# A change to a kernel

A Trainium2 kernel in Tile. Each change is traced through the code before it is run; then its result is given, and at the end why.

## The inputs

From the reference program:

~~~python
D_MODEL = 1024
BATCH = 1
SEQ = 512
DEPTH = 2
CHUNK = 64
HEAD_DIM = 64
N_MIX_HEADS = D_MODEL // HEAD_DIM
MEM_HEADS = 4
SELF_HEADS = N_MIX_HEADS - MEM_HEADS
SWA_KV_HEADS = 3
SWA_GROUP = SELF_HEADS // SWA_KV_HEADS
WINDOW = 128
WINDOW_CHUNKS = WINDOW // CHUNK
ROT_DIM = HEAD_DIM // 4
ROT_HALF = ROT_DIM // 2
ROPE_THETA = 500000.0
FOX_BLOCK = 128
MEM_LEN = 256
D_FF = ((8 * D_MODEL // 3 + 127) // 128) * 128
N_EXPERTS = 8
TOP_K = 2
EXPERT_BLOCK = 128
LN_EPS = 1e-5
NEG = -1e30
ATTN_SCALE = HEAD_DIM ** -0.5
DN_ALPHA = (2.0 * DEPTH) ** 0.25
DN_BETA = (8.0 * DEPTH) ** -0.25
N_SWA_LAYERS = (DEPTH + 1) // 2
N_FOX_LAYERS = DEPTH // 2
SWA_IN = (SELF_HEADS + 2 * SWA_KV_HEADS + MEM_HEADS) * HEAD_DIM
FOX_IN = (3 * SELF_HEADS + MEM_HEADS) * HEAD_DIM + SELF_HEADS
kernel_name = "hybrid_swa_fox_memxattn_deepnorm_moe"
_drawn_inputs = setup_inputs
def setup_inputs(seed: int = 0) -> dict:
    key = jax.random.key(seed)
    ks = jax.random.split(key, 20)
    nrm = jax.random.normal
    f32 = jnp.float32
    x = nrm(ks[0], (BATCH, SEQ, D_MODEL), f32)
    mem = nrm(ks[1], (BATCH, MEM_LEN, D_MODEL), f32)
    offset = jax.random.randint(ks[2], (BATCH, 1), 0, 1 << 16, dtype=jnp.int32)
    positions = offset + jnp.arange(SEQ, dtype=jnp.int32)[None, :]
    sd = D_MODEL ** -0.5
    sf = D_FF ** -0.5
    return {
        "x": x,
        "mem": mem,
        "positions": positions,
        "w_in_swa": nrm(ks[3], (N_SWA_LAYERS, D_MODEL, SWA_IN), f32) * sd,
        "attn_sinks": nrm(ks[4], (N_SWA_LAYERS, SELF_HEADS), f32) * 0.5,
        "w_in_fox": nrm(ks[5], (N_FOX_LAYERS, D_MODEL, FOX_IN), f32) * sd,
        "b_forget": jax.random.uniform(ks[6], (N_FOX_LAYERS, SELF_HEADS), f32, 1.0, 4.0),
        "w_mem_kv": nrm(ks[7], (DEPTH, D_MODEL, 2 * MEM_HEADS * HEAD_DIM), f32) * sd,
        "w_out": nrm(ks[8], (DEPTH, D_MODEL, D_MODEL), f32) * sd * DN_BETA,
        "ln_attn_g": 1.0 + 0.02 * nrm(ks[9], (DEPTH, D_MODEL), f32),
        "ln_attn_b": 0.02 * nrm(ks[10], (DEPTH, D_MODEL), f32),
        "w_ffn_in": nrm(ks[11], (N_SWA_LAYERS, D_MODEL, 2 * D_FF), f32) * sd,
        "w_ffn_out": nrm(ks[12], (N_SWA_LAYERS, D_FF, D_MODEL), f32) * sf * DN_BETA,
        "w_router": nrm(ks[13], (N_FOX_LAYERS, D_MODEL, N_EXPERTS), f32) * sd,
        "b_router": 0.01 * nrm(ks[14], (N_FOX_LAYERS, N_EXPERTS), f32),
        "w_exp_in": nrm(ks[15], (N_FOX_LAYERS, N_EXPERTS, D_MODEL, 2 * D_FF), f32) * sd,
        "w_exp_out": nrm(ks[16], (N_FOX_LAYERS, N_EXPERTS, D_FF, D_MODEL), f32) * sf * DN_BETA,
        "ln_ffn_g": 1.0 + 0.02 * nrm(ks[17], (DEPTH, D_MODEL), f32),
        "ln_ffn_b": 0.02 * nrm(ks[18], (DEPTH, D_MODEL), f32),
    }
def setup_inputs(seed=0):
    import zlib
    import numpy as np
    out = dict(_drawn_inputs(seed))
    spreads = {}
    factors = {'attn_sinks': 39.954, 'b_router': 3.446}
    for name, (base, spread) in spreads.items():
        noise = np.random.default_rng([zlib.crc32(name.encode()), seed]).standard_normal(out[name].shape)
        drawn = base * np.exp(spread * noise) if base else spread * noise
        out[name] = __import__('jax').numpy.asarray(drawn.astype(out[name].dtype))
    for name, factor in factors.items():
        out[name] = (out[name] * factor).astype(out[name].dtype)
    return out
~~~

## The kernel

This version passes the check below. Parts that the changes do not touch are left out, as marked.

~~~python
import math
from contextlib import ExitStack
import concourse.bass as bass
import concourse.tile as tile
from concourse import mybir
from concourse._compat import with_exitstack
FT = mybir.dt.float32
BF = mybir.dt.bfloat16
FH = mybir.dt.float16
I32 = mybir.dt.int32
AF = mybir.ActivationFunctionType
OP = mybir.AluOpType
AX = mybir.AxisListType
PSUM = bass.MemoryType.PSUM
D = 1024
S = 512
NT = S // 128
KD = D // 128
FF = 2816
KF = FF // 128
HD = 64
NH = 12
MH = 4
ML = 256
NEXP = 8
ALPHA = 4.0 ** 0.25
EPS = 1e-5
NEG = -1e30
INV_FREQ = [1.0, 0.1939227432012558, 0.03760603070259094, 0.007292664609849453,
            0.0014142135623842478, 0.00027424818836152554, 5.3182957344688475e-05, 1.0313385246263351e-05]
TWO_PI = 2.0 * math.pi
C1 = 6.28125
C2 = 1015.0 / 524288.0
C3 = TWO_PI - C1 - C2
PI_F = 3.1415925
MAGIC = 12582912.0
SW = 256.0
SX = 4.0
SM = 16.0
SA = 16.0
SQ = 8.0
SV = 8.0
SP = 4096.0
SG = 32768.0
DS = 1.0 / (SX * SW)
CS = HD ** -0.5 / (SQ * SQ)
CHUNK = 2096
PIECE = 1048
CAP = [156, 128, 148, 130, 140, 136, 168, 128]
TURN = [0, 6, 2, 5, 3, 4, 1, 7]
NDEEP = 4
LAST = NEXP - 1
CMAX = max(CAP)
FAR = 4096.0
NRAW = 3
PN = 2
KEEP = 1
PRE = 4
LDV = 2
NQK = 3
ORDS, ORDX = "WFSOTMLN", "wFSTMNLO"
SWAF = "k0+20 k1+21 k2+22 k3+23 00 10 01 11 02 12 - 03 13 - o o o o o"
FOXC = "vv vv q k hh h h - hh h h - hh h h - h h h h h h h h - - o o o oo -"
# ... lines 64 to 69 stand in the diff
GROUPS = ((0, 1024), (1024, 1024), (2048, 768))
class Weights:
    only = 0
    def __init__(self, nc, raw, hl):
        self.nc, self.raw, self.hl = nc, raw, hl
        self.first, self.chunks = [0], []
        self.dma, self.cut, self.hcut, self.hpos = 0, 0, 0, 0
        self.wait = []
        self.done = 0
        self.deep, self.more = None, 0
        self.from_ = 1 << 30
        self.piece = PIECE
        self.shut = True
    def widen(self, pool, n):
        self.deep, self.more = pool, n
    def add(self, *parts):
        for src, n in parts:
            assert n <= CHUNK
            self.chunks.append([src, n, None, None])
        self.first.append(len(self.chunks))
        return len(self.first) - 2
    def load(self):
        while self.dma < len(self.chunks):
            i = self.dma - self.from_
            if i >= 0 and self.shut:
                return
            pool, back = self.raw, NRAW
            if i >= NRAW:
                if self.deep is None:
                    return
                ring = NRAW + self.more
                pool = self.raw if i % ring < NRAW else self.deep
                back = ring
            if self.dma >= self.cut + back:
                return
            c = self.chunks[self.dma]
            t = c[2] = pool.tile([128, CHUNK], FT, name="raw", bufs=NRAW if pool is self.raw else self.more)
            src = c[0]() if callable(c[0]) else c[0]
            self.nc.sync.dma_start(split_like(t[:, :c[1]], src), src)
            self.dma += 1
            if self.only == self.dma:
                return
    def load_n(self, n):
        self.only = self.dma + n
        self.load()
        self.only = 0
    def upper(self, force):
        if self.hcut >= len(self.chunks):
            return False
        c = self.chunks[self.hcut]
        if c[3] is None:
            if self.hcut - NHL >= self.done:
                assert not force
                return False
            c[3] = [self.hl.tile([128, CHUNK], FH, name=n) for n in ("wh", "wl")]
        if c[2] is None:
            self.load()
            if c[2] is None:
                assert not force
                return False
        t, (h, l) = c[2], c[3]
        p, e = self.hpos, min(self.hpos + self.piece, c[1])
        self.nc.scalar.activation(h[:, p:e], t[:, p:e], AF.Copy, scale=SW)
        self.wait.append((t[:, p:e], h[:, p:e], l[:, p:e], e == c[1]))
        self.hpos = e
        if e == c[1]:
            self.hcut, self.hpos = self.hcut + 1, 0
        return True
    def lower(self):
        src, h, l, end = self.wait.pop(0)
        self.nc.vector.scalar_tensor_tensor(l, src, SW, h, op0=OP.mult, op1=OP.subtract)
        if end:
            self.cut += 1
            self.load()
    def tick(self, n=1, force=False):
        for _ in range(n):
            new = self.upper(force)
            if self.wait and (len(self.wait) > LAG or not new):
                self.lower()
    def need(self, i):
# ... lines 150 to 182 left out
def trunk_kernel(ctx, tc, x, mem, positions, w_in_swa, attn_sinks, w_in_fox, b_forget, w_mem_kv, w_out,
# ... lines 184 to 187 left out
    rawp = ctx.enter_context(tc.tile_pool(name="rawp", bufs=NRAW))
# ... lines 189 to 193 left out
    ps = ctx.enter_context(tc.tile_pool(name="ps", bufs=1, space=PSUM))
    ctx.enter_context(tc.manual_schedule())
    def bank(name="A"):
        return ps.tile([128, 512], FT, name="bk", tag="A", bufs=4)
    def bank2():
        return ps.tile([128, 2, 512], FT, name="bk2", tag="S", bufs=2)
# ... lines 200 to 321 left out
        R["before"] = base.tile([128, 128], BF, name="before")
        nc.vector.tensor_scalar(R["before"], jp, 0.0, None, op0=OP.is_gt)
# ... lines 324 to 334 left out
    def transposed(src, dst, t, before=lambda q: None):
# ... lines 336 to 453 left out
    def att_trans(it):
# ... lines 455 to 459 left out
        for j0 in range(0, nh * nkb, 4):
            n = min(4, nh * nkb - j0)
            b = bank().rearrange("p (k n) -> p k n", n=128)
            for j in range(n):
                hh, kb = divmod(j0 + j, nkb)
                nc.tensor.transpose(b[:, j, :], it["P"][:, hh, kb * 128:(kb + 1) * 128], identf)
            o = (slice(None), slice(j0, j0 + n))
# ... lines 467 to 486 left out
    class Att:
# ... lines 488 to 491 left out
        def step(self, it=None, fill=()):
# ... lines 493 to 506 left out
            if b:
                todo["T"] = lambda: lows.extend(att_trans(b))
# ... lines 509 to 1007 left out
    crow, room, full, spare, turn, first, before, ones, wr, br = [
        R[n] for n in ("crow", "room", "full", "spare", "turn", "first", "before", "ones", "wr", "br")]
# ... lines 1010 to 1047 left out
    def turn1(t):
        pT[t] = op.tile([128, 2, KD, 128], FH, name="P", bufs=3)
        transposed(xtok[:, t, :], (pT[t][:, 0], pT[t][:, 1]), 0, lambda q: pair(t, q))
# ... lines 1051 to 1070 left out
                                 start=i == 0, stop=i == t)
        c = slice(t0, t1)
        cross(posm[:, c], posm[:, c],
              pb[:, 32 + t0 * NEXP:32 + t1 * NEXP].rearrange("p (t e) -> p t e", e=NEXP), OP.add)
    def first_list(t0, t1):
        n = t1 - t0
        own = small.tile([128, NT, NEXP], FT, name="own")[:, :n]
        cross(own, posm[:, t0:t1], oh0[:, None, :].to_broadcast([128, n, NEXP]), OP.mult)
        nc.vector.tensor_reduce(pos0[:, t0:t1], own, axis=AX.X, op=OP.add)
        for t in range(t0, t1):
            nc.vector.tensor_scalar(oh_[0][:, t, :CAP[0]], iota_c[:, :CAP[0]], pos0[:, t:t + 1], None, op0=OP.is_equal)
    C0 = CAP[0]
    CM = min(C0, 128)
    xe_out = []
    def choose(js, ts):
        for j in js:
            i, k = divmod(j, KD)
            for t in ts:
                v = rows_of(i, t)[:, k // 4, k % 4 * 128:k % 4 * 128 + 128]
                o = xe_out[i][:, k // 4, k % 4 * CM:k % 4 * CM + CM]
                nc.tensor.matmul(o, v, oh_[0][:, t, :CM], start=k % 4 == 0 and t == 0, stop=t == NT - 1,
                                 skip_group_check=True)
                if C0 > CM:
                    o = xe_out[2][:, j * (C0 - CM):(j + 1) * (C0 - CM)]
                    nc.tensor.matmul(o, v, oh_[0][:, t, CM:C0], start=j == 0 and t == 0, stop=t == NT - 1,
                                     skip_group_check=True)
    def chosen_to(XA, i, parts, f):
        for q in parts:
            if q < 2:
                o, v = XA[i][:, 4 * q:4 * q + 4, :CM], xe_out[i][:, q, :4 * CM]
            elif C0 > CM:
                n = KD * (C0 - CM)
                o, v = XA[i][:, :, CM:C0], xe_out[2][:, i * n:i * n + n]
            else:
                continue
            f(o, v.rearrange("p (k c) -> p k c", k=o.shape[1]))
    oh_ = []
    def aside(t, h, k):
        if (t, h, k) == (2, 0, 3):
            route(0)
        if (t, h, k) == (3, 0, 3):
            route(1)
            ranks(0, 2, *rank_tmp())
        if (t, h, k) == (3, 0, 5):
            turn1(2)
        if (t, h, k) == (3, 1, 3):
            route(2)
            ranks(2, 3, *rank_tmp())
        if (t, h, k) == (3, 1, 11):
            oh_.append(op.tile([128, NT, CMAX], FH, name="PTh", bufs=2))
            pb3 = bank()
            choice(pb3)
            places_of(0, 3, pb3)
        if (t, h, k) == (3, 1, 15):
            xe_out.extend([bank2(), bank2(), bank()])
    def fox_all():
        yield from mem_items(Qm, KM1, VM1, op, 6)
        for p in range(4):
            yield from fox_items(p)
        for pair in zip(fox_items(4), fox_items(5)):
            yield from pair
        yield from (None,) * 3
    def fox_fills(n):
        for ch in n:
            if ch == "v":
                yield v_fill(vs.pop(0))
            if ch == "h":
                p, h, w = order.pop(0)
                yield qk_fill(p, w, 256 * h, 256 * h + 256)
            if ch in "qk":
                for h in range(2):
                    order.remove((0, h, int(ch == "k")))
                yield qk_fill(0, int(ch == "k"))
            if ch == "o":
                yield lambda: out_half(u_o1, mixT, gb1, *out_left.pop(0), turn1, aside)
    out_left = [(t, h) for t in range(NT) for h in range(2)]
    gb1 = ln_load(op, ln_attn_g[1], ln_attn_b[1])
    order = [(p, h, w) for p in range(4) for h in range(2) for w in (1, 0)]
    order += [(p, h, w) for h in range(2) for p in (4, 5) for w in (1, 0)]
    for it, n in zip(fox_all(), FOXC.split(), strict=True):
# ... lines 1151 to 1164 stand in the diff
    for i in range(NT):
        nc.tensor.matmul(pb[:, 64:64 + NEXP], ones, selb[:, i, :], start=i == 0, stop=i == NT - 1)
    choose(range(2 * KD), [NT - 1])
    fo.close()
    mix1.close()
    cx.close()
    deepx, dp = phase("rawd")
    W.widen(dp, NDEEP)
    W.load_n(PRE)
    mex, me = phase("moe")
    def small_t(name, shape, dt=FT):
        return me.tile(shape, dt, name=name)
    g4 = small_t("g4", V4)
    posS = small_t("posS", V3)
    XE = {}
    def blocks(s):
        return [(r, min(128, CAP[s] - r)) for r in range(0, CAP[s], 128)]
    def places(pool, col, c):
        oh = pool.tile([128, NT, CMAX], FH, name="oh", bufs=2)
        for t in range(NT):
            nc.vector.tensor_scalar(oh[:, t, :c], iota_c[:, :c], col(t), None, op0=OP.is_equal)
        return oh
    def fetch(pool, oh, n, rows_too=True):
        b = bank()
        idx = pool.tile([128, 2], I32, name="idx", bufs=2)
        to = pool.tile([128, 2], I32, name="to", bufs=2)
        rows = []
        for r, m in n:
            i = r // 128
            for t in range(NT):
                nc.tensor.matmul(b[:m, 2 * i:2 * i + 2], oh[:, t, r:r + m], tid[:, t, :], start=t == 0,
                                 stop=t == NT - 1)
        for r, m in n:
            i = r // 128
            if not rows_too:
                break
            nc.vector.tensor_copy(idx[:m, i:i + 1], b[:m, 2 * i:2 * i + 1])
            g = pool.tile([128, D], FT, name=f"xg{i}")
            nc.gpsimd.indirect_dma_start(out=g[:m, :], out_offset=None, in_=x2d,
                                         in_offset=bass.IndirectOffsetOnAxis(ap=idx[:m, i:i + 1], axis=0))
            rows.append(g)
        sums_at(pool, b, n, to)
        return rows, b, idx, to
    def sums_at(pool, b, n, to):
        w = pool.tile([128, 2], FT, name="tow", bufs=2)
        for r, m in n:
            i = r // 128
            nc.vector.scalar_tensor_tensor(w[:m, i:i + 1], b[:m, 2 * i + 1:2 * i + 2], 1.0, spare[:m, i:i + 1],
                                           op0=OP.subtract, op1=OP.mult)
            nc.vector.tensor_add(to[:m, i:i + 1], w[:m, i:i + 1], b[:m, 2 * i:2 * i + 1])
    def add_rows(y, to, i, m):
        nc.gpsimd.indirect_dma_start(out=total, out_offset=bass.IndirectOffsetOnAxis(ap=to[:m, i:i + 1], axis=0),
                                     in_=y[:m, :], in_offset=None, compute_op=OP.add)
    def flip(rows, n, xe):
        for (r, m), g in zip(n, rows):
            for q in range(2):
                b = bank().rearrange("p (k n) -> p k n", n=128)
                for k in range(4):
                    nc.tensor.transpose(b[:, k, :m], g[:m, (4 * q + k) * 128:(4 * q + k + 1) * 128],
                                        identf[:m, :m])
                o = (slice(None), slice(4 * q, 4 * q + 4), slice(r, r + m))
                high(xe[0][o], b[:, :, :m], SX)
                low(xe[1][o], b[:, :, :m], SX, xe[0][o])
    def gate_pair(pool, C, w, xe, act, i, tick, nj=2):
        wh, wl = w
        b = bank2()
        for jj in range(nj):
            f = slice(jj * 128, jj * 128 + 128)
            for s in range(2):
                for k in range(KD):
                    mm3(b[:, jj, s * C:s * C + C], wh[:, s, k, f], wl[:, s, k, f], xe[0][:, k, :C], xe[1][:, k, :C],
                        k == 0, k == KD - 1)
                tick()
        b = b[:, :nj]
        sa = pool.tile([128, 4, CMAX], FT, name="sa", bufs=nj)[:, :nj]
        j = slice(nj * i, nj * i + nj)
        def first():
            nc.scalar.activation(sa[:, :, :C], b[:, :, :C], AF.Silu, scale=DS)
        def second():
            nc.vector.scalar_tensor_tensor(sa[:, :, :C], b[:, :, C:2 * C], DS * SA, sa[:, :, :C], op0=OP.mult,
                                           op1=OP.mult)
        def third():
            high(act[0][:, j, :C], sa[:, :, :C])
        def fourth():
            low(act[1][:, j, :C], sa[:, :, :C], 1.0, act[0][:, j, :C])
        return first, second, third, fourth
    def down_group(C, w, act, acc, k0, kn, tick):
        wh, wl = w
        for d in range(4):
            f = slice(d * 128, d * 128 + 128)
            o = acc[d // 2][:, (d % 2) * C:(d % 2) * C + C]
            for k in range(kn):
                kk = k0 + k
                first = kk == 0 and d % 2 == 0
                lastk = kk == KF - 1
                nc.tensor.matmul(o, wh[:, k, f], act[0][:, kk, :C], start=first, stop=False, skip_group_check=True)
                nc.tensor.matmul(o, wh[:, k, f], act[1][:, kk, :C], start=False, stop=False, skip_group_check=True)
                nc.tensor.matmul(o, wl[:, k, f], act[0][:, kk, :C], start=False, stop=lastk, skip_group_check=True)
            tick()
    def blocks_of(C, u, n, c0, nb, xe, b, tick, passes=(0, 1, 2)):
        for kk in range(0, KD, 2):
            a = W.first[u] + kk // 2
            wh = W.need_high(a) if 2 not in passes else W.need(a)[0]
            wl = None if 2 not in passes else W.need(a)[1]
            for f in range(nb):
                o = b[:, f // 2, (f % 2) * C:(f % 2) * C + C]
                for k in (kk, kk + 1):
                    c = (k - kk) * n + c0 + f * 128
                    for p in passes:
                        w = (wl if p == 2 else wh)[:, c:c + 128]
                        nc.tensor.matmul(o, w, xe[p == 1][:, k, :C], start=p == 0 and k == 0 and f % 2 == 0,
                                         stop=p == 2 and k == KD - 1, skip_group_check=True)
            if nb == 4 or kk % 4:
                tick()
            if c0 + nb * 128 == n and 2 in passes:
                W.free(u, kk // 2 + 1)
    def quad(C, b, up, sa, act, j0, nb):
        v = b[:, :nb // 2, :2 * C].rearrange("p a (f c) -> p a f c", c=C)
        sv = sa[:, :nb, :C].rearrange("p (a f) c -> p a f c", f=2)
        j = slice(j0, j0 + nb)
        if not up:
            return [lambda: nc.scalar.activation(sv, v, AF.Silu, scale=DS)]
        return [lambda: nc.vector.scalar_tensor_tensor(sv, v, DS * SA, sv, op0=OP.mult, op1=OP.mult),
                lambda: high(act[0][:, j, :C], sa[:, :nb, :C]),
                lambda: nc.gpsimd.tensor_sub(act[1][:, j, :C], sa[:, :nb, :C], act[0][:, j, :C])]
    def down_wide(C, u, act, acc, k0, kn, tick):
        wh, wl = unit(u, D)
        for j in range(0, kn, 2):
            for d in range(KD):
                c = slice(d * 128, d * 128 + 128)
                o = acc[d // 2][:, (d % 2) * C:(d % 2) * C + C]
                for k in (j, j + 1):
                    kk = k0 + k
                    first = kk == 0 and d % 2 == 0
                    nc.tensor.matmul(o, wh[:, k, c], act[0][:, kk, :C], start=first, stop=False, skip_group_check=True)
                    nc.tensor.matmul(o, wh[:, k, c], act[1][:, kk, :C], start=False, stop=False, skip_group_check=True)
                    nc.tensor.matmul(o, wl[:, k, c], act[0][:, kk, :C], start=False, stop=kk == KF - 1,
                                     skip_group_check=True)
                if d % 4 == 3:
                    tick()
            if j + 2 < kn:
                W.free(u, j // 2 + 1)
    def rows_out(s, C, acc, g, to):
        yt = mx.tile([128, KD, CMAX], FT, name="yt")
        def lift(q):
            nc.scalar.activation(yt[:, 2 * q:2 * q + 2, :C], acc[q][:, :2 * C].rearrange("p (d c) -> p d c", c=C),
                                 AF.Copy, scale=1.0 / (SA * SW * SG))
        def turn_back(r, m, h, yr):
            i, c = r // 128, slice(512 * h, 512 * h + 512)
            b = bank()
            for d in range(4):
                nc.tensor.transpose(b[:m, d * 128:(d + 1) * 128], yt[:, 4 * h + d, r:r + m], identf)
            nc.scalar.activation(yr[:m, c], b[:m, :], AF.Identity, scale=g[:m, i:i + 1])
            if s == LAST - 1:
# ... lines 1319 to 1325 stand in the diff
        return steps
    def join(x, m, c, b, g, st):
        nc.vector.scalar_tensor_tensor(x[:m, c], b[:m, :], g, x[:m, c], op0=OP.mult, op1=OP.add)
        nc.vector.bn_stats(st, x[:m, c])
    def down_direct(C, w, act, acc, k0, kn, tick, cols=((0, 512),), between=None):
        wh, wl = w
        for c0, c1 in cols:
            o, c = (acc[0][:C, c0:c1] if len(acc) == 1 else acc[c0 // 256][:C, :256]), slice(c0, c1)
            for k in range(kn):
                kk = k0 + k
                a, b = act[0][:, kk, :C], act[1][:, kk, :C]
                nc.tensor.matmul(o, a, wh[:, k, c], start=kk == 0, stop=False, skip_group_check=True)
                nc.tensor.matmul(o, a, wl[:, k, c], start=False, stop=False, skip_group_check=True)
                nc.tensor.matmul(o, b, wh[:, k, c], start=False, stop=kk == KF - 1, skip_group_check=True)
                if k % 2:
                    tick()
            if between:
                between(c0, c1)
    def down_rows(pool, C, n, acc, put):
        yt = pool.tile([128, 4, CMAX], FT, name="yt")
        for q in range(2):
            nc.scalar.activation(yt[:, 2 * q:2 * q + 2, :C],
                                 acc[q][:, :2 * C].rearrange("p (d c) -> p d c", c=C), AF.Copy, scale=1.0 / (SA * SW))
        def later():
            for r, m in n:
                b = bank()
                for d in range(4):
                    nc.tensor.transpose(b[:m, d * 128:(d + 1) * 128], yt[:, d, r:r + m], identf)
                put(r, m, b)
        return later
    V2 = [128, NEXP, NEXP]
    a2, b2, c2 = small_t("a2", V2), small_t("b2", V2), small_t("c2", V2)
    cnt, key, slot, cntS, nits, cum8 = [small_t(n, [128, NEXP]) for n in ("cnt", "key", "slot", "cntS", "nits", "cum8")]
    ose = small_t("ose", V2)
    more = small_t("more", [128, NEXP, NT])
    toti = small_t("toti", [128, 1], I32)
    def look(o, m, v, tmp):
        cross(tmp, m, v[:, None, :].to_broadcast(V2), OP.mult)
        nc.vector.tensor_reduce(o, tmp, axis=AX.X, op=OP.add)
    top = small_t("top", [128, NEXP])
    over = small_t("over", [128, NEXP, NT])
    tot = small_t("tot", [128, 1])
    def beyond():
        nc.vector.max(out=top, in_=key)
        cross(over, top[:, :, None].to_broadcast([128, NEXP, NT]), full, OP.is_gt)
        nc.vector.tensor_reduce(tot, over.rearrange("p a b -> p (a b)"), axis=AX.X, op=OP.add)
        nc.vector.tensor_copy(toti, tot)
    def order_of():
        nc.vector.scalar_tensor_tensor(key, oh0, FAR * NEXP, first, op0=OP.mult, op1=OP.add)
        nc.vector.scalar_tensor_tensor(key, pb[:, 64:64 + NEXP], float(NEXP), key, op0=OP.mult, op1=OP.add)
        nc.vector.tensor_copy(cnt, pb[:, 64:64 + NEXP])
        cross(a2, key[:, None, :].to_broadcast(V2), key[:, :, None].to_broadcast(V2), OP.is_gt)
        nc.vector.tensor_reduce(slot, a2, axis=AX.X, op=OP.add)
        cross(ose, slot[:, None, :].to_broadcast(V2), turn[:, :, None].to_broadcast(V2), OP.is_equal)
        look(cntS, ose, cnt, b2)
        cross(more, cntS[:, :, None].to_broadcast([128, NEXP, NT]), room, OP.is_gt)
    def lower(o, v):
        nc.vector.tensor_scalar(o, v, SX, None, op0=OP.mult)
    XE[0] = XA
    chosen_to(XA, 0, range(3), lambda o, v: high(o, v, SX))
    chosen_to(XA, 1, range(2), lower)
    chosen_to(XA, 1, range(2, 3), lambda o, v: high(o, v, SX))
    xTx.close()
    eidf = small_t("eidf", [128, NEXP])
    eid = small_t("eid", [128, NEXP], I32)
    sel = [small_t("sel1", V3), small_t("sel2", V3)]
    t3 = small_t("t3", V3)
    pr = small_t("pr", [128, 8, NT])
    gt = small_t("gt", [128, 6, NT])
    gateE = small_t("gateE", V3)
    gateS = small_t("gateS", V3)
    parts = small_t("parts", [128, NT, NEXP, 3], FH)
    def chosen(o, i, v):
        cross(t3, sel[i], v, OP.mult)
        nc.vector.tensor_reduce(o, t3, axis=AX.X, op=OP.add)
    def lists():
        look(eidf, ose, iota8, a2)
        nc.vector.tensor_copy(eid, eidf)
        cross(g4, ose[:, None, :, :].to_broadcast(V4), posm[:, :, None, :].to_broadcast(V4), OP.mult)
        nc.vector.tensor_reduce(posS, g4, axis=AX.X, op=OP.add)
# ... lines 1406 to 1449 left out
    pend, calm = [], []
    def late_work():
        while pend:
            pend.pop(0)()
    def tick():
        if pend:
            pend.pop(0)()
        if calm:
            next(chores, None)
        W.tick(1 if W.hcut >= W.done + LEAD else 2)
    X = {}
    st6 = small_t("st6", [128, 2, 12])
    st7 = small_t("st7", [128, 24])
    def own_gates(s, oh, b):
        g = me.tile([128, 2], FT, name="gown", bufs=2)
        for r, m in blocks(s):
            i = r // 128
            o = b[:m, 8 + 3 * i:11 + 3 * i]
            for t in range(NT):
                nc.tensor.matmul(o, oh[:, t, r:r + m], parts[:, t, s, :], start=t == 0, stop=t == NT - 1)
        for r, m in blocks(s):
            i = r // 128
            o = b[:m, 8 + 3 * i:11 + 3 * i]
            nc.vector.tensor_reduce(g[:m, i:i + 1], o, axis=AX.X, op=OP.add)
        return g
    def residual(s, rows):
        X[s] = [me.tile([128, D], FT, name="x6"), rows[1]] if len(rows) > 1 else [rows[0]]
        for (r, m), x, o in zip(blocks(s), X[s], rows):
            nc.scalar.activation(x[:m, :], o[:m, :], AF.Copy, scale=ALPHA)
    def sums_of(s, idx):
        for i, (r, m) in enumerate(blocks(s)):
            nc.gpsimd.indirect_dma_start(out=X[s][i][:m, :], out_offset=None, in_=total,
                                         in_offset=bass.IndirectOffsetOnAxis(ap=idx[:m, i:i + 1], axis=0),
                                         compute_op=OP.add)
    def rows_done(s, i, st, to):
        m = blocks(s)[i][1]
        norm_rows(X[s][i][:m, :], st[:m, :], 1.0, gbx, m)
        nc.gpsimd.indirect_dma_start(out=out[0], out_offset=bass.IndirectOffsetOnAxis(ap=to[:m, i:i + 1], axis=0),
                                     in_=X[s][i][:m, :], in_offset=None, bounds_check=S - 1, oob_is_err=False)
    def token_sums(t):
        nc.gpsimd.dma_start(xtok[:, t, :], total[t * 128:(t + 1) * 128, :], accum_op=OP.add)
    mvs = small_t("mvs", [128, NT, 2])
    lnw = small_t("lnw4", [128, 4, NT])
    def stats(t):
        st = small.tile([128, 12], FT, name="st")
        for h in range(2):
            nc.vector.bn_stats(st[:, 6 * h:6 * h + 6], xtok[:, t, 512 * h:512 * h + 512])
        nc.vector.bn_aggr(mvs[:, t, :], st)
    def norm_out(t, gb):
        centred(xtok[:, t, :], mvs[:, t, 0:1], lnw[:, 3, t:t + 1], gb, 128)
        nc.scalar.dma_start(out[0, t * 128:(t + 1) * 128, :], xtok[:, t, :])
    jobs = {}
    def at(s, i, f):
        jobs.setdefault((s, i), []).append(f)
    L6 = LAST - 1
    at(L6 - 1, 9, lambda: residual(L6, rows))
    at(L6, 5, lambda: sums_of(L6, at_[L6][0]))
    for t in range(NT):
        at(L6, 5, lambda t=t: token_sums(t))
        at(L6, 7 if t < 2 else 8, lambda t=t: stats(t))
        at(L6, 10 + t, lambda t=t: norm_out(t, gbx))
    at(L6, 9, lambda: inverse(lnw, mvs[:, :, 1], 1.0))
    at(L6, 9, lambda: residual(LAST, rows))
    for i in range(len(blocks(L6))):
        at(LAST, 11 + i, lambda i=i: rows_done(L6, i, st6[:, i, :], at_[L6][1]))
    g7 = small_t("g7", [128, 1])
    at(LAST, 2, lambda: nc.vector.tensor_scalar(g7[:CAP[LAST]], G[LAST][:CAP[LAST], 0:1],
                                              1.0 / (SA * SW * SG), None, op0=OP.mult))
    at(LAST, 4, lambda: sums_of(LAST, at_[LAST][0]))
    at_, G = {}, {}
    yl = xtok[:, 0, :]
    for s in range(NEXP):
        C = CAP[s]
        act = [mx.tile([128, KF, CMAX], FH, name=f"act{i}", bufs=1) for i in range(2)]
        halves_of = [(u_ei[s][2 * g + up], n, c, min(4, (n - c) // 128), up, (c0 + c) // 128)
                     for g, (c0, n) in enumerate(GROUPS) for up in range(2) for c in range(0, n, 512)]
        sas = {}
        for i, (u, n, c, nb, up, j0) in enumerate(halves_of):
            if not up:
                sas[j0] = mx.tile([128, 4, CMAX], FT, name="sa", bufs=2)
            if (s, i) == (0, 0):
                ahead = [bank2(), bank2()]
                for v, b in zip(halves_of[:2], ahead):
                    blocks_of(C, *v[:4], XE[s], b, lambda: None, (0, 1))
            if s == 0 and i < 2:
                b = ahead[i]
                blocks_of(C, u, n, c, nb, XE[s], b, tick, (2,))
            else:
                b = bank2()
                blocks_of(C, u, n, c, nb, XE[s], b, tick)
            pend.extend(quad(C, b, up, sas[j0], act, j0, nb))
            if (s, i) == (0, 3):
                calm.append(True)
            if (s, i) == (0, 9):
                G[0] = own_gates(0, oh0_, bank())
            if (s, i) == (0, 2):
                oh0_ = places(me, lambda t: pos0[:, t:t + 1], CAP[0])
            if (s, i) == (0, 3):
                _, _, *at_[0] = fetch(me, oh0_, blocks(0), False)
            if s + 1 < NEXP:
                if i == 2:
                    oh = places(me, lambda t: posS[:, t, s + 1:s + 2], CAP[s + 1])
                if i == 4:
                    rows, _, *at_[s + 1] = fetch(me, oh, blocks(s + 1))
                if i == (6 if s else 10):
                    G[s + 1] = own_gates(s + 1, oh, bank())
                if i == 8:
                    ready(s + 1, rows)
            for f in jobs.get((s, i), ()) if i < 11 else ():
                f()
        if s < LAST:
            acc = [bank() for _ in range(4)]
            for gi, u in enumerate(u_eo[s]):
                kn = min(4, KF - 4 * gi)
                down_wide(C, u, act, acc, 4 * gi, kn, tick)
                W.free(u)
                for f in jobs.get((s, 11 + gi), ()):
                    f()
            pend.extend(rows_out(s, C, acc, G[s], at_[s][1]))
        else:
            for gi, u in enumerate(u_eo[s]):
                h, (k0, kn) = gi // 3, KG[gi % 3]
                if k0 == 0:
                    acc = [bank() for _ in range(1 + h)]
                last = k0 + kn == KF
                def rest(c0, c1, acc=acc, h=h):
                    for q in range(c0, c1, 256):
                        c, i = slice(512 * h + q, 512 * h + q + 256), 2 * h + q // 256
                        v = acc[1][:, :256] if h and q else acc[0][:, q:q + 256]
                        pend.append(lambda c=c, i=i, v=v: (join(X[s][0], C, c, v, g7[:C, :], st7[:C, 6 * i:6 * i + 6]),
                                                           nc.scalar.activation(yl[:C, c], v[:C], AF.Identity, scale=g7[:C])))
                    if h:
                        late_work()
                down_direct(C, unit(u, 512), act, acc, k0, kn, tick, ((0, 256), (256, 512)) if h else ((0, 512),),
                            rest if last else None)
                W.free(u)
                for f in jobs.get((s, 11 + gi), ()):
                    f()
    late_work()
    rows_done(LAST, 0, st7, at_[LAST][1])
    mxx.close()
    nit = nc.values_load(toti[0:1, 0:1], min_val=0, max_val=NEXP * NT,
                         skip_runtime_bounds_check_because="a count of blocks, at most four for each expert")
    lx, lp = phase("over")
    with tc.If(nit > 0, preferred_fallthrough_block=False):
        C = CAP[LAST]
        itc = lp.tile([128, 1], FT, name="itc")
        nc.gpsimd.memset(itc, 0.0)
        add_rows(yl, at_[LAST][1], 0, C)
        with tc.For_i(0, nit) as _:
            z = lp.tile([128, 8, NEXP], FT, name="z")
            nc.vector.tensor_reduce(nits, more, axis=AX.X, op=OP.add)
            look(cum8, upto8, nits, c2)
            nc.vector.tensor_scalar(z[:, 0], cum8, itc, None, op0=OP.is_le)
            nc.vector.tensor_reduce(z[:, 1, 0:1], z[:, 0], axis=AX.X, op=OP.add)
            nc.vector.tensor_scalar(z[:, 2], iota8, z[:, 1, 0:1], None, op0=OP.is_equal)
            nc.vector.tensor_sub(z[:, 3], cum8, nits)
            cross(z[:, 3], z[:, 3], z[:, 2], OP.mult)
            nc.vector.tensor_reduce(z[:, 1, 1:2], z[:, 3], axis=AX.X, op=OP.add)
            nc.vector.tensor_sub(z[:, 1, 1:2], itc, z[:, 1, 1:2])
            cross(z[:, 4], crow, z[:, 2], OP.mult)
            nc.vector.tensor_reduce(z[:, 1, 2:3], z[:, 4], axis=AX.X, op=OP.add)
            nc.vector.scalar_tensor_tensor(z[:, 1, 2:3], z[:, 1, 1:2], 128.0, z[:, 1, 2:3], op0=OP.mult, op1=OP.add)
            cross(z[:, 5], eidf, z[:, 2], OP.mult)
            nc.vector.tensor_reduce(z[:, 1, 3:4], z[:, 5], axis=AX.X, op=OP.add)
            ei = lp.tile([128, 2], I32, name="ei")
            nc.vector.tensor_copy(ei[:, 0:1], z[:, 1, 3:4])
            nc.vector.tensor_scalar(z[:, 6], iota8, z[:, 1, 3:4], None, op0=OP.is_equal)
            nc.vector.tensor_scalar(itc, itc, 1.0, None, op0=OP.add)
            pc = lp.tile([128, NT, NEXP], FT, name="pc")
            pq = lp.tile([128, NT], FT, name="pq")
            cross(pc, posS, wide(z[:, 2]), OP.mult)
            nc.vector.tensor_reduce(pq, pc, axis=AX.X, op=OP.add)
            nc.vector.tensor_scalar(pq, pq, z[:, 1, 2:3], None, op0=OP.subtract)
# ... lines 1624 to 1641 left out
                r = rawp.tile([128, CHUNK], FT, name="raw", bufs=NRAW)
# ... lines 1643 to 1699 left out
~~~

## The check

Each version is built for the chip and then run in the instruction-level simulator with its race detector on. The run must end, and the outputs must be finite and agree with the reference within bounds. A version can fail by a data race, a semaphore race, a deadlock, NaN or inf, wrong values, a read of memory that it has not written, or a refusal by the build. The simulator fills memory that was never written with NaN and refuses most reads of bytes that still belong to an earlier tile. Tile gives a tile its slot at its first write; tiles of one tag take their slots in the order in which the code first writes them, while other ready work may be reordered; a deadlock over slots is found when the kernel is built.

## Change 1, to the kernel above

~~~diff
--- before.py
+++ after.py
@@ -64,6 +64,7 @@
 BO = "m0mm1m23"
 NHL = 7
 LAG = 1
+REST = 3
 LEAD = 6
 QUADS = KF // 4
 KG = ((0, 8), (8, 7), (15, 7))
@@ -1151,14 +1152,13 @@
         att.step(it, list(fox_fills(n)))
     assert not order and not vs
     finish(u_o1, mixT, gb1, out_left, turn1, aside)
+    turn1(NT - 1)
     first_list(0, NT - 1)
-    turn1(NT - 1)
-    choose(range(0, 8), range(3))
     pb = bank()
     route(NT - 1, pb)
     for _ in range(4):
         W.upper(True)
-    choose(range(8, 2 * KD), range(3))
+    choose(range(2 * KD), range(3))
     ranks(NT - 1, NT, *rank_tmp())
     places_of(NT - 1, NT, pb)
     first_list(NT - 1, NT)
@@ -1319,7 +1319,7 @@
                 join(X[s][i], m, c, b, g[:m, i:i + 1], st6[:m, i, 6 * h:6 * h + 6])
             if h:
                 add_rows(yr, to, i, m)
-        steps = [lambda: (lift(0), lift(1)), lambda: (lift(2), lift(3))]
+        steps = [lambda: (lift(0), lift(1)), lambda: (lift(2), lift(3))] + [lambda: None] * REST
         for r, m in blocks(s):
             yr = mx.tile([128, D], FT, name="yr", bufs=2)
             steps += [lambda r=r, m=m, h=h, yr=yr: turn_back(r, m, h, yr) for h in range(2)]
~~~

### Trace

1. The hunks, in order.
- Hunk 1 adds the constant `REST = 3`; no memory.
- Hunk 2 moves `turn1(NT - 1)` ahead of `first_list(0, NT - 1)` and merges the two `choose` calls into one, placed after `pb = bank()`, `route(NT - 1, pb)` and four `W.upper(True)`. It touches `pT[3]` (tag P), `oh_[0]`, `pos0`, `posm`, `xe_out`, PSUM tags A (bufs=4) and S (bufs=2).
- Hunk 3 puts three empty steps between the `lift` steps and the `turn_back` steps in `pend`. It touches `yt`, `yr`, `total`, tag A, `X[s]`, `st6`.

2. Swap of `turn1(3)` and `first_list(0, 3)`. `turn1` reads `xtok[:, 3, :]` and writes `pT[3]`. `first_list` reads `posm[:, 0:3]` and `oh0`, both set up in `aside` at (3, 1, 11), and writes `pos0[:, 0:3]` and `oh_[0][:, t, :156]`. The printed lines share no bytes. The bodies of `transposed` and `pair` are left out. `first_list` still precedes its reader `choose`.

3. Accumulation flags in `choose`. With C0 = 156 and CM = 128, the order of matmuls is the same as before: j = 0..15, t = 0..2. j=0 starts `xe_out[0][:, 0]` and `xe_out[2]`; j=4 starts `xe_out[0][:, 1]`; j=8 and j=12 start the two banks of `xe_out[1]`; j=15 writes columns 420..448 of `xe_out[2]`. Each bank gets one start, on its first matmul, and the groups use disjoint columns, the idiom the Trainium skill's "PSUM — Partial Sum Buffer" gives. `pb` is a separate tile, so the starts in `route` do not reach these banks.

4. Can tag A run out of slots? `xe_out[2] = bank()` is created in `aside` at (3, 1, 15), and `pb` later. Before the change `xe_out[2]` was first written at `choose` j=0, ahead of `route(3, pb)`; now `pb` is first written in `route`, then `xe_out[2]`. A slot goes at the first write and tiles of a tag follow the write order of the code. Both are long-lived: `pb` until `order_of`, `xe_out[2]` until `chosen_to`. That is 2 of 4 slots in either order, and `pb3` and the banks of `transposed` are finished with before. For S, `xe_out[0]` was already created before `turn1(3)` and its first write moves past that of no other tile of S in the printed lines; `xe_out[1]` was already written after `route`. The body of `route` is left out. No cycle shows.

5. When do the delayed steps run? For s < LAST, `pend` receives 2 lifts, 3 empties, then 2 steps per block (4 for CAP > 128, 2 for CAP = 128): 9 or 7 entries. `halves_of` has 12 entries: i=0..3 and 4..7 with nb=4, up = 0,0,1,1; i=8..11 with nb = 4,2,4,2. `blocks_of` ticks 4 times for nb=4. In expert s+1: i=0 pops lift, lift, empty, empty and appends Silu0. i=1 pops empty, tb0, tb1, tb2 and appends Silu1. i=2 pops tb3, Silu0, Silu1, and appends 3. i=3 pops those 3. The backlog is gone by i=3.

6. Does tag S deadlock on the later Silu? b0 (i=0) and b1 (i=1) hold both slots. i=2 takes `b = bank2()` and writes it at kk=0, before any tick of i=2, while Silu0, the only reader of b0, is traced at the second tick of i=2. Before the change the backlog was 6: i=0 pops 4, i=1 pops tb2, tb3, Silu0, so Silu0 was traced before i=2's first matmul. Now TensorE's matmul into b2 needs b0 released, which needs Silu0 on ScalarE.

7. Following that to a cycle. The kernel runs under `tc.manual_schedule()`. On ScalarE, Silu0 sits behind tb3's `nc.scalar.activation(yr[:m, c], b[:m, :], ...)`, which needs tb3's transposes on TensorE, traced at the first tick of i=2, after the kk=0 matmuls into b2. The same skill page states that ScalarE's queue is strict FIFO and that matmuls start in program order. With trace order kept: matmul b2 waits for Silu0, Silu0 waits behind tb3's activation, which waits for transposes behind matmul b2. This first arises at expert 1, since CAP[0] = 156 gives two blocks. For one-block experts (7 entries) Silu0 pops at the last tick of i=1, in time. The cycle breaks only if ready work is reordered; how far `manual_schedule` permits that is left as a doubt here.

8. Remaining places. `rows_out(5)` drains by i=2 of L6, before `sums_of(L6)` and `token_sums` at i=5. `rows_out(6)` has 4 steps, drained by i=2 of LAST, before `sums_of(LAST)` at i=4 and `rows_done` at 11. `G` and `to` (bufs=2) are rewritten at i=6 and i=4, after the drain. `sas[0]` is written by Silu0 at tick 2 of i=2, before its multiply is appended. Data order is intact.

9. Weighing. Hunk 2 and the data order of hunk 3 close. The one fault is the wait cycle over tag S of steps 6 and 7: the third tile is written in trace before the first one's reader. A scheduler that hoists Silu0 would escape it, but the manual schedule points to trace order. The forecast is a deadlock found at build.

Verdict before the run: it deadlocks (chance of passing: 22 in 100).

### Result

The version deadlocked.

~~~text
DeadlockException: Deadlock detected!
Tile bk2_11282 (needed by I-11283, InstMatmult from kernel.py::1275) is waiting for a slot of tag 'S' of pool 'ps' (bufs=2); all of that tag's slots are held by bk2_11032, bk2_11145.
Tile raw_11322 (needed by I-11323, InstDMACopy from kernel.py::109) is waiting for a slot of tag 'raw' (without tag= or offset=, a tile's tag is its name) of pool 'rawp' (bufs=3); all of that tag's slots are held by raw_10886, raw_11242, raw_11280.
If the tiles on a line above must be live at the same time, raise bufs= for their tag or give some of them another tag.
  line 1696, in kernel: with tile.TileContext(nc) as tc:
~~~

## Trying a fix

Steps 6 and 7 found it: bk2_11282, needed by the matmul at line 1275, is b2, and bk2_11032 and bk2_11145 are b0 and b1. The waiting raw_11322 likely follows. With 6 + REST steps ahead, Silu0 meets its eighth tick only if a two-block expert has one rest.

~~~diff
--- before.py
+++ after.py
@@ -1320,5 +1320,6 @@
             if h:
                 add_rows(yr, to, i, m)
-        steps = [lambda: (lift(0), lift(1)), lambda: (lift(2), lift(3))] + [lambda: None] * REST
+        steps = [lambda: (lift(0), lift(1)), lambda: (lift(2), lift(3))]
+        steps += [lambda: None] * (REST + 2 - 2 * len(blocks(s)))
         for r, m in blocks(s):
             yr = mx.tile([128, D], FT, name="yr", bufs=2)
~~~

Both block counts now give 7 entries: 2 + 1 + 4 or 2 + 3 + 2. Silu0 is the eighth pop, the last tick of i=1, before b2 is written; Silu1 pops at i=2, before b3. The multiply of b2 pops in i=3 and that of b3 at i=4, in time. The margin is zero ticks. The moved `choose` was scheduled already; races there, or faults in left-out bodies, remain the risk. Chance of passing: 88 in 100.

The patched version passed the check.

The run confirms that seven queued entries build and pass; the patched version was not run on a chip. The patch cures the fault. Six of the seven experts that go through `rows_out` have two blocks and give up two of the three empty steps; expert 1, with one block, keeps all three. One empty step is the most that keeps Silu0 ahead of the first write of b2 for a two-block expert; with none, Silu0 is traced at the seventh tick. The first two hunks were not run alone.

## Why change 1 failed

The three empty steps moved Silu0, the reader that frees b0, behind the first write of b2, which takes the slot of b0. They also moved tb3 there, ahead of Silu0: its activation waits for transposes that stand behind the blocked matmul on TensorE, and Silu0 stands behind that activation on ScalarE.

Under the kept trace order, data and queue order alone cannot make a reader traced before the first write of the tile that takes its slot wait on that write. A reader traced later closes a cycle when work ahead of it in its queue waits, directly or through another engine, for that write. The rule comes from the code, from `bufs=2`, and from the Trainium skill's "PSUM — Partial Sum Buffer": ScalarE's queue is strict FIFO and matmuls start in program order. Before the change the shorter backlog left one tick to spare.

On a chip. The build stops while the instructions are being ordered, so no program exists and nothing reaches a chip.

The trace in hindsight. Steps 5 to 7 decided it: the counts 9 and 7, the pop order and the earlier backlog of 6 recount correctly. Step 8 is false in "`rows_out(6)` has 4 steps": it has 9, of which 4 are `turn_back`; its drain by i=2 holds. The result settles step 7's doubt: under `tc.manual_schedule()` no reordering broke the cycle over tag S. Steps 2 and 4 rested on the left-out `transposed`, `pair` and `route`; the patched version keeps that reordering, so it holds in the check. The trace named no second fault, and the runs showed none.

To carry over. When, under a kept trace order, steps are added to a queue of deferred work that also carries the readers of PSUM tiles, count pops per tick and check that each reader is traced before the first write of the tile that needs its slot under the tag's `bufs`, or else that neither the reader nor anything ahead of it in its queue waits, directly or through another engine, for that write. Count it for the longest backlog, here the experts with two blocks.
